# A change to a kernel

A Trainium2 kernel in raw Bass. Each change is traced through the code before it is run; then its result is given, and at the end why.

## The inputs

From the reference program:

~~~python
D_MODEL = 2048
BATCH = 1
SEQ = 256
DEPTH = 1
CHUNK = 64
EPS = 1e-6
N_MOD = 9
D_FF = 5632
SSD_D_INNER = 2048
SSD_HEAD_DIM = 64
SSD_HEADS = SSD_D_INNER // SSD_HEAD_DIM
SSD_GROUPS = 8
SSD_STATE = 128
SSD_CONV = 4
SSD_XBC = SSD_D_INNER + 2 * SSD_GROUPS * SSD_STATE
ATT_HEADS = 16
ATT_KV_HEADS = 4
ATT_HEAD_DIM = 128
ATT_WIDTH = ATT_HEADS * ATT_HEAD_DIM
ATT_KV_WIDTH = ATT_KV_HEADS * ATT_HEAD_DIM
IDX_HEADS = 16
IDX_HEAD_DIM = 64
TOPK_MAX = 256
Q_BLOCK = 128
ALIBI_MAX_BIAS = 8.0
N_BRANCH = 2
IN_SPLITS = (SSD_D_INNER, SSD_XBC, SSD_HEADS, ATT_WIDTH, ATT_KV_WIDTH, ATT_KV_WIDTH,
             IDX_HEADS * IDX_HEAD_DIM, IDX_HEAD_DIM, IDX_HEADS, N_BRANCH * D_MODEL)
D_IN_PROJ = sum(IN_SPLITS)
kernel_name = 'hybrid_ssd_dsa_macaron_block'
~~~

The reference program's inputs, by name, type and shape:

~~~text
x: float32 [1, 256, 2048]
c: float32 [1, 2048]
positions: int32 [1, 256]
w_ada: float32 [1, 2048, 18432]
b_ada: float32 [1, 18432]
norm_ffn1: float32 [1, 2048]
ffn1_w1: float32 [1, 2048, 5632]
ffn1_w3: float32 [1, 2048, 5632]
ffn1_w2: float32 [1, 5632, 2048]
norm_mix: float32 [1, 2048]
w_in: float32 [1, 2048, 14448]
ssd_conv_w: float32 [1, 4, 4096]
ssd_conv_b: float32 [1, 4096]
ssd_dt_bias: float32 [1, 32]
ssd_a_log: float32 [1, 32]
ssd_d: float32 [1, 32]
ssd_norm: float32 [1, 2048]
q_norm: float32 [1, 128]
k_norm: float32 [1, 128]
w_br_ssd: float32 [1, 2048, 2048]
w_br_att: float32 [1, 2048, 2048]
w_out: float32 [1, 2048, 2048]
norm_ffn2: float32 [1, 2048]
ffn2_w1: float32 [1, 2048, 5632]
ffn2_w3: float32 [1, 2048, 5632]
ffn2_w2: float32 [1, 5632, 2048]
~~~

## The kernel

This version passes the check below. Parts that the changes do not touch are left out, as marked.

~~~python
from contextlib import ExitStack
import numpy as np
import concourse.bass as bass
from concourse import mybir
F32 = mybir.dt.float32
F32R = mybir.dt.float32r
I32 = mybir.dt.int32
ALU = mybir.AluOpType
ACT = mybir.ActivationFunctionType
AX = mybir.AxisListType
P = 128
T = 256
HALF = T // P
D = 2048
KT = D // P
FF = 5632
NB = 512
FBLK = FF // NB
QB = D // NB
UNIT = 2 * NB
UPB = KT // 2
RAW = 4
SPLIT = 4
# ... lines 24 to 29 left out
ADA_COLS = 1024
# ... lines 31 to 35 left out
ADA_FIRST = 4
ADA_SHARE = (1, 4, 7)
N_SHARE = len(ADA_SHARE)
ADA_PEELED = (0, 2)
ADA_TRIP = 2
# ... lines 41 to 49 left out
ADA_MERGE = ADA_MIX + ADA_MIXED
# ... lines 51 to 87 left out
def build(nc, x, c, positions, w_ada, b_ada, norm_ffn1, ffn1_w1, ffn1_w3, ffn1_w2, norm_mix, w_in,
# ... lines 89 to 95 left out
    def region(size):
        at = base[0]
# ... lines 98 to 101 left out
    w_hi = place("w_hi", region(SPLIT * UNIT * 4), [SPLIT, UNIT], F32R)
    w_lo = place("w_lo", region(SPLIT * UNIT * 4), [SPLIT, UNIT], F32R)
# ... lines 104 to 110 left out
    vecT = place("vecT", region(114 * 4), [114])
# ... lines 112 to 170 left out
    c_row = place("c_row", at_temp + 39 * KB + 64, [P])
# ... lines 172 to 225 left out
    gates = (gate_ffn, gate_mix, gate_ffn)
# ... lines 227 to 237 left out
    h_dram = nc.dram_tensor("h_spill", (P, HALF, D), F32).ap()
    psum = ctx.enter_context(nc.psum_tensor("psum", [P, 8, NB], F32))
    def sem(name):
        return ctx.enter_context(nc.semaphore(name))
    raw_in = [sem(f"raw_in{k}") for k in range(RAW)]
    hi_ready = sem("hi_ready")
    split_ready = sem("split_ready")
    unit_done = sem("unit_done")
# ... lines 246 to 252 left out
    fold_step = sem("fold_step")
    fold_summed = sem("fold_summed")
    ada_summed = sem("ada_summed")
# ... lines 256 to 263 stand in the diff
    cols_ready = sem("cols_ready")
    cact_ready = sem("cact_ready")
    squares = sem("squares")
# ... lines 267 to 295 left out
    gate_turned = sem("gate_turned")
    gate_copied = sem("gate_copied")
    gate_out = sem("gate_out")
# ... lines 299 to 304 stand in the diff
    pair_read = [sem("pair_read0"), sem("pair_read1")]
    pos_in = sem("pos_in")
# ... lines 307 to 313 stand in the diff
    xs_blocked = sem("xs_blocked")
    xs_stored = sem("xs_stored")
    xs_moved = sem("xs_moved")
# ... lines 317 to 353 left out
    dist_ready = sem("dist_ready")
    sq_ready = sem("sq_ready")
    head_sums = sem("head_sums")
# ... lines 357 to 365 stand in the diff
    logits_ready = sem("logits_ready")
    exp_done = sem("exp_done")
    inv_ready = sem("inv_ready")
# ... lines 369 to 387 left out
    MIX = FFN_UNITS
    FRONT = MIX + 2 * UPB
    FRONT_COLS = SSD_H + G0 - KI0
    FRONT_KT = KT // 2
    FRONT_UNITS = range(FRONT, FRONT + 2)
# ... lines 393 to 420 left out
    SET_START = (0, 16, 32, 48, 64)
# ... lines 422 to 444 left out
    ADDED = [(0, at_unit["w3", 1, 5], 4), (1, at_unit["w1", 2, 5], 4), (0, at_unit["w3", 1, 7], 4),
# ... lines 446 to 479 left out
    def early_source(n):
# ... lines 481 to 484 left out
        return rows_cols(w1 if w == "w1" else w3, 2 * P * u, slice(block * NB, (block + 1) * NB))
# ... lines 486 to 489 left out
    BLOCK = 3 * UPB
    SECOND = 2 * UPB
    PEELED = (len(EARLY), FIRST + SECOND + BLOCK)
# ... lines 493 to 498 stand in the diff
        return w[row:row + 2 * P, cols].rearrange("(k p) n -> p k n", p=P)
    def blocked(o):
        f, i = divmod(o.n0, FBLK)
# ... lines 502 to 507 left out
        before = sum(1 for i in range(o.n0) if not blocked(At(i)))
        return At(before) if blocked(o) else o + (before - o.n0)
    def span(start, size):
        return slice(start, start + size) if isinstance(start, int) else bass.ds(start, size)
    def ffn_sources(f, first, i):
        w1, w3, w2 = ffn_w[f]
        if first:
            cols = (slice(0, NB), slice(0, NB), slice(NB, 2 * NB))
            return [rows_cols((w1, w3, w1)[w], 2 * P * j, cols[w]) for w, j in FIRST_ORDER]
        w2_rows = w2[span(i * NB, NB), :]
        cols = span((i + 1) * NB, NB)
# ... lines 519 to 526 left out
        cols = slice((FBLK - 1) * NB, FBLK * NB)
# ... lines 528 to 543 left out
    def ada_slot(m):
        first, merge, ffn2 = ADA_FIRST * KT, ADA_MERGE * KT, ADA_FFN2 * KT
# ... lines 546 to 553 left out
        before = landed + ((ffn2 - merge) // 2 if slot >= 2 else 0)
# ... lines 555 to 572 left out
    def ada_unit_after(where, w):
        if where in (0, 1):
            at = [ada_at(where, i) for i in range(ADA_PEELED[where] * KT)]
        elif where == "trip":
            at = [i * 5 // 4 for i in range(ADA_TRIP * KT)]
        elif where == "merge":
            at = [1 + 2 * i for i in range(KT)]
        else:
            at = [1 + i * 7 // 4 for i in range(KT)]
        return at.index(w) if w in at else None
# ... lines 583 to 592 left out
    BATCHES = ((ADA_FIRST, ADA_MIX), (ADA_MIX, ADA_FFN2), (ADA_FFN2, N_ADA))
# ... lines 594 to 606 left out
    def by_bands(half, src=aT_raw):
# ... lines 608 to 610 left out
    def _(sp):
        def load_unit(n, source):
            s = n.slot(RAW)
            if n.n0 >= RAW:
                sp.wait_ge(split_ready, n.count(plus=1 - RAW))
            sp.dma_start(as2(raw[:, s, :]), source).then_inc(raw_in[s], 16)
        def load_ada(m, source):
            slot, _, free = ada_slot(m)
            if free is not None:
                sp.wait_ge(ada_used, free)
            sp.dma_start(ada_row(slot), source).then_inc(ada_in[slot], 16)
        sp.dma_start(h[:], x[0].rearrange("(s p) d -> p s d", p=P)).then_inc(x_in, 16)
        for u in range(LATE[0]):
            if u < RAW:
                sp.wait_ge(ada_used, ada_own(FIRST_UNITS_AFTER[u]))
            load_unit(At(u), early_source(u))
        for f in range(2):
# ... lines 628 to 632 left out
            for u, source in enumerate(peeled):
# ... lines 634 to 636 left out
                if i is not None:
                    e, k = divmod(i, KT)
                    e += (ADA_FIRST, ADA_FFN2)[f]
                    if f and i == 0:
                        sp.wait_ge(unit_done, n)
# ... lines 642 to 659 left out
            for n in range(MIX, M0):
                for g in range(GROUPS):
                    if n == ssd_start[g] - 2:
                        if g == 0:
                            sp.wait_ge(cum_stored, 16)
                        if g >= 2:
                            sp.wait_ge(seg_ready, g - 1)
                        sp.dma_start(cum_spread[:, g % 2], cum_dram[4 * g:4 * g + 4, :].rearrange("(o r) n -> o r n", o=1)
                                     .broadcast_to((P, 4, T))).then_inc(cum_in[g % 2], 16)
                if n in FRONT_UNITS:
# ... lines 670 to 672 left out
                    sp.wait_ge(split_ready, n + 1 - RAW)
# ... lines 674 to 684 left out
            sp.wait_ge(o_done, HEADS)
            with sp.Fori(0, QB - 2) as trip:
                for u, source in enumerate(merge_sources(1, trip)):
# ... lines 688 to 691 left out
            gate_cols = [slice(base + (QB - 1) * NB, base + QB * NB) for base in (G0, G0 + D)]
            last = slice((QB - 1) * NB, QB * NB)
            quarter = {b: ffn_w2_sources(w_out[0][b * NB:(b + 1) * NB, :]) for b in (QB - 2, QB - 1)}
            closing = (block_sources(w_in[0], gate_cols[0]) + block_sources(w_in[0], gate_cols[1])
                       + block_sources(w_br_ssd[0], last) + block_sources(w_br_att[0], last)
                       + [quarter[b][2 * q + k] for b, q in MIX_CLOSING for k in range(2)])
            for u, source in enumerate(closing):
# ... lines 699 to 702 left out
        for q in range(QB):
            cols = slice(q * NB, (q + 1) * NB)
            to = out[0].rearrange("(s p) d -> p s d", p=P)[:, :, cols]
            if q < QB - 1:
# ... lines 707 to 716 stand in the diff
        nc.gpsimd.memset(upper[:], 1.0).then_inc(consts, 1)
        nc.gpsimd.memset(ones[:], 1.0).then_inc(consts, 1)
        nc.gpsimd.memset(mhalf[:], -0.5).then_inc(consts, 1)
# ... lines 720 to 731 left out
        def inverse_root(dst, mid, src, size, signal):
            nc.gpsimd.tensor_scalar(mid, src, 1.0 / size, EPS, ALU.mult, ALU.add).then_inc(mean_ready, 1)
# ... lines 734 to 745 left out
        def load_first(m):
# ... lines 747 to 759 left out
            for r, source in enumerate(sources):
                size = ADA_COLS // len(sources)
                dst = ada_row(slot)[:, r * size:(r + 1) * size].rearrange("p (c n) -> p c n", c=2)
                pool.dma_start(dst, source).then_inc(first_in[slot], 16)
        def move_merged(b):
# ... lines 765 to 767 left out
            for to in range(BANDS):
                pool.dma_start(mT_raw[32 * to:32 * (to + 1)],
                               act_dram[:, to, :].rearrange("(b c) n -> c b n", b=BANDS)).then_inc(merged_moved, 16)
        def bands_to(dst, src, moved):
            for to in range(BANDS):
                pool.dma_start(dst[32 * to:32 * (to + 1)], src[:, to, :].rearrange("(b c) n -> c b n", b=BANDS)).then_inc(moved, 16)
        def move_act(o):
# ... lines 775 to 778 left out
            for to in range(BANDS):
                pool.dma_start(aT_raw[32 * to:32 * (to + 1)],
                               act_dram[:, to, :].rearrange("(b c) n -> c b n", b=BANDS)).then_inc(act_moved, 16)
# ... lines 782 to 795 left out
        for n in range(MIX, M1):
# ... lines 797 to 813 left out
            for i, b in enumerate([at_block["k"]] + [at_block["q"] + j for j in range(4)]):
# ... lines 815 to 826 left out
    @block.scalar
    def _(act):
        done = [0]
# ... lines 830 to 836 stand in the diff
                         (ssd_conv_b, 32), (q_norm, 1), (k_norm, 1)):
            rows(vecs[row:row + count, :], v[0].rearrange("(r n) -> r n", n=P))
            row += count
# ... lines 840 to 846 left out
        def cast(n):
            act.wait_ge(raw_in[n.slot(RAW)], n.count(each=RAW, plus=1) * 16)
            if n.n0 >= SPLIT:
                act.wait_ge(unit_done, n.count(plus=1 - SPLIT))
            size = UNIT
            if n.per == 0 and n.n0 in FRONT_UNITS:
                act.wait_ge(front_in[n.n0 - FRONT], 16)
                size = FRONT_KT * FRONT_COLS
            nc.scalar.activation(w_hi[:, n.slot(SPLIT), 0:size], raw[:, n.slot(RAW), 0:size], ACT.Copy).then_inc(hi_ready, 1)
# ... lines 856 to 867 left out
        def square(f, q):
            cols = slice(q * NB, (q + 1) * NB)
            for half in range(HALF):
                if f and q == QB - 1:
                    act.wait_ge(half_ready, f) if half == 0 else act.wait_ge(h_ready, f * QB)
# ... lines 873 to 926 left out
        def keep(i):
            act.wait_ge(unit_done, KEPT_TO[i] + 1)
# ... lines 929 to 933 left out
        def silu(o, bank=0):
            act.wait_ge(prod_ready, o.count()) if o.n0 else None
            nc.scalar.activation(silu_a[:], psum[:, bank:bank + HALF, :], ACT.Silu).then_inc(silu_ready, 1)
        def moved_hi(o, n):
            act.wait_ge(act_moved, moves(o).count(plus=1) * 16 * BANDS)
            act.wait_ge(unit_done, n.count())
# ... lines 940 to 942 left out
        def act_hi(o, bank=4, dst=aT_hi):
# ... lines 944 to 946 left out
        def early():
            for n in range(SPLIT, len(EARLY)):
# ... lines 949 to 957 left out
                if n - 3 == at_unit["w1", 0, 7]:
                    act.wait_ge(unit_done, n - 2)
# ... lines 960 to 963 left out
                if n - 3 == at_unit["w1", 1, 7]:
                    act.wait_ge(unit_done, n - 2)
# ... lines 966 to 969 left out
        def ffn(f):
# ... lines 971 to 974 left out
            else:
                cast_units(n0 + W1_DONE + LAG)
                act.wait_ge(unit_done, n0 + W1_DONE)
                silu(At(o0))
            def second(n, o):
                for u in range(SECOND):
                    cast_units(n.n0 + u + 1)
                    if u == 4:
                        act.wait_ge(unit_done, n.n0)
# ... lines 984 to 986 left out
            def hidden(n, o):
                for u in range(BLOCK):
# ... lines 989 to 996 left out
                    if u == UPB - 1 + LAG:
                        act.wait_ge(unit_done, (n + UPB).count())
# ... lines 999 to 1008 left out
            for u in range(2 * UPB):
# ... lines 1010 to 1014 left out
                if u == UPB - 1 + LAG:
                    act.wait_ge(unit_done, n + UPB)
# ... lines 1017 to 1026 left out
        def close_tail(f, n):
            cast_units(n + 12)
            for q in range(QB):
                if q < QB - 1:
                    act.wait_ge(h_ready, (f - 1) * QB + q + 1)
                square(f, q)
                if f == 1 and q == QB - 1:
                    act.dma_start(h_dram, h[:]).then_inc(h_spilled, 16)
# ... lines 1035 to 1048 left out
        def conv_in(b):
            act.wait_ge(unit_done, end[b])
# ... lines 1051 to 1077 left out
        def conv_silu(b):
# ... lines 1079 to 1081 left out
            first = 0 if kind[b] == "xs" else 4 * i
            nc.scalar.activation(dst[:, first:first + 4, :], conv[:], ACT.Silu).then_inc(conv_out, 1)
# ... lines 1084 to 1095 left out
        def z_out(b):
            i = WBLOCKS[b][1]
            act.wait_ge(unit_done, end[b])
# ... lines 1099 to 1101 left out
        def front_copy():
            act.wait_ge(unit_done, FRONT_END)
# ... lines 1104 to 1116 left out
        def qi_out(b):
            i = WBLOCKS[b][1]
            act.wait_ge(unit_done, end[b])
# ... lines 1120 to 1122 left out
            ins.then_inc(pair_read[b % 2], 1)
        def v_out(b):
            act.wait_ge(unit_done, end[b])
# ... lines 1126 to 1132 stand in the diff
                act.wait_ge(head_sums, i)
            for half in range(HALF):
                ins = nc.scalar.activation(sq[:, half, :], psum[:, pair(b) + half, :], ACT.Square)
            ins.then_inc(sq_ready, 1)
        def k_out():
            act.wait_ge(head_turned, 1)
            act.wait_ge(h_spilled, 16)
            for j in range(2):
                ins = nc.scalar.activation(kT_hi[:, 2 * j:2 * j + 2, :], psum[:, 5 + j, :].rearrange("p (k t) -> p k t", k=2),
                                           ACT.Copy, scale=vecT[:, 113:114])
            ins.then_inc(head_ready, 1)
        def q_out(i, j):
            act.wait_ge(head_turned, 1 + 2 * i + j + 1)
            act.wait_ge(q_scale_ready, 1)
            nc.scalar.activation(qT_hi[:, 2 * j:2 * j + 2, :], psum[:, 7, :].rearrange("p (k t) -> p k t", k=2),
                                 ACT.Copy, scale=q_scale[:, 0:1]).then_inc(head_ready, 1)
# ... lines 1149 to 1193 left out
        def gate_out(n, b, which):
            act.wait_ge(unit_done, n.count())
# ... lines 1196 to 1211 left out
        def mixer():
# ... lines 1213 to 1286 left out
                    gate_out(At(M2 + UPB), b, 0)
                if u == 18:
                    gate_out(At(M2 + 2 * UPB), b, 1)
# ... lines 1290 to 1296 stand in the diff
        norm_first()
        ffn(0)
        norm(1)
# ... lines 1300 to 1303 left out
    def _(dve):
        done = [0]
        def sub(n):
            dve.wait_ge(hi_ready, n.count(plus=1))
            size = FRONT_KT * FRONT_COLS if n.per == 0 and n.n0 in FRONT_UNITS else UNIT
            nc.vector.tensor_tensor(w_lo[:, n.slot(SPLIT), 0:size], raw[:, n.slot(RAW), 0:size],
                                    w_hi[:, n.slot(SPLIT), 0:size], ALU.subtract).then_inc(split_ready, 1)
        def sub_units(upto):
            while done[0] < upto:
                sub(At(done[0]))
                done[0] += 1
        def ada_add(m, k):
# ... lines 1316 to 1323 left out
            else:
                dve.wait_ge(ada_used, m.count())
                nc.vector.scalar_tensor_tensor(out=acc[:], in0=src, scalar=cact[:, k:k + 1], in1=acc[:],
                                               op0=ALU.mult, op1=ALU.add).then_inc(ada_used, 1)
        def ada_acc_of(e):
            return ada_acc[e.n0 % 2 if ADA_FIRST <= e.n0 < ADA_MIX or e.n0 >= ADA_FFN2 else 0]
        def fold(e, which=range(ADA_COLS // FOLD_COLS)):
# ... lines 1331 to 1333 left out
            at = e + -BATCHES[i][0]
            where = fold_s[:, at.n0, :] if e.per == 0 else fold_s[:, bass.ds(at.trip * at.per + at.n0, 1), :]
            dve.wait_ge(ada_used, At((e.n0 + 1) * KT, e.per * KT, e.trip).count())
            for c in which:
# ... lines 1338 to 1342 left out
                nc.vector.tensor_reduce(dst, fold_tmp[:].rearrange("p (b r) -> p b r", r=FOLD), AX.X, ALU.add).then_inc(fold_step, 1)
        def mods_out(i, bank):
            e, last = BATCHES[i]
            cols = slice(8 * e, 8 * last)
            dve.wait_ge(fold_summed, i + 1)
            nc.vector.tensor_tensor(modT[:, cols], psum[:, bank, 0:8 * (last - e)], badaT[:, cols],
                                    ALU.add).then_inc(mod_ready, last - e)
        def mod_first(e):
# ... lines 1351 to 1354 left out
            nc.vector.tensor_tensor(both(modT), psum[:, 4 + e % 2, 0:2 * count].rearrange("p (c k) -> p c k", c=2),
                                    both(badaT), ALU.add).then_inc(mod_ready, 1)
            dve.wait_ge(mod_ready, e + 1)
            part = slice(tile, tile + count)
# ... lines 1359 to 1374 stand in the diff
            dve.wait_ge(pos_ready, 1)
            nc.vector.tensor_scalar(pos_row[:], pos_row[:], 6, None, ALU.arith_shift_right)
            nc.vector.tensor_scalar(pos_col[:], pos_col[:], 6, None, ALU.arith_shift_right).then_inc(pos_ready, 1)
# ... lines 1378 to 1380 left out
        def sum_squares(f):
            dve.wait_ge(squares, QB * (f + 1))
            nc.vector.tensor_reduce(row_sums[:], ssum[:], AX.X, ALU.add).then_inc(sums_ready, 1)
        dve.wait_ge(cact_ready, 1)
        def ada_first(m):
# ... lines 1386 to 1395 left out
            size = ADA_COLS // each
# ... lines 1397 to 1430 left out
        def lo(f, j):
# ... lines 1432 to 1462 left out
        def plain_shift():
            dve.wait_ge(shift_hi, 1)
            nc.vector.tensor_tensor(xu_lo[:, :, SHIFT], twice(modT[:, mod_cols(3)]), xu_hi[:, :, SHIFT],
                                    ALU.subtract).then_inc(shift_lo, 1)
        def plain_lo(j):
            dve.wait_ge(uhi_ready, j + 1)
            nc.vector.tensor_tensor(xu_lo[:, 2 * j:2 * j + 2, 0:T], xT_raw[:, 2 * j:2 * j + 2, :],
                                    xu_hi[:, 2 * j:2 * j + 2, 0:T], ALU.subtract).then_inc(ulo_ready, 1)
# ... lines 1471 to 1473 left out
        def plain_scale():
            dve.wait_ge(unit_done, end[0])
# ... lines 1476 to 1490 left out
        def norm(f):
            first = (0, MIX, ffn_base[1])[f]
# ... lines 1493 to 1495 left out
            nc.vector.tensor_scalar(rbase[:], row_sums[:], 1.0 / D, EPS, ALU.mult, ALU.add).then_inc(row_mean, 1)
# ... lines 1497 to 1517 left out
        def prod(o, n, bank=2):
            dve.wait_ge(unit_done, n.count())
# ... lines 1520 to 1534 left out
        def act_lo(o, bank=4, hi=aT_hi, lo=aT_lo):
            dve.wait_ge(ahi_ready, o.count(plus=1))
            nc.vector.tensor_tensor(lo[:], psum[:, bank:bank + 2, :].rearrange("p b (k t) -> p (b k) t", k=2),
                                    hi[:], ALU.subtract).then_inc(alo_ready, 1)
        def y_add(o, q, n, banks=(6, 4, 6, 4)):
            bank = banks[q]
            dve.wait_ge(unit_done, n.count())
# ... lines 1542 to 1546 left out
            nc.vector.tensor_tensor(y[:, :, cols], psum[:, bank:bank + HALF, :], y[:, :, cols], ALU.add).then_inc(y_added, 1)
        def add_kept(count):
            i, last, bank = ADDED[count]
            dve.wait_ge(unit_done, last + 1)
# ... lines 1551 to 1553 left out
            nc.vector.tensor_tensor(kept(i), psum[:, bank:bank + HALF, :], kept(i), ALU.add).then_inc(part_added, 1)
# ... lines 1555 to 1577 left out
        def ffn(f):
# ... lines 1579 to 1662 left out
            sub_units(n + 2)
            prod(At(o + 1), At(n))
            sub_units(n + 4)
# ... lines 1666 to 1669 left out
            sub_units(n + 10)
            close_all(2 * f, n, adds, 0.5)
        def close_all(k, n, adds, factor):
            gates_done[0] = k * (QB + 1)
            for q in range(2):
# ... lines 1675 to 1680 stand in the diff
            if k == 0:
                plain_shift()
                for j in range(3):
                    plain_lo(j)
                sub_units(MIX + 2)
                plain_lo(3)
                sub_units(MIX + 3)
            close_quarter(k, n, adds, factor)
            if k == 0:
                plain_lo(4)
                sub_units(MIX + 4)
                plain_lo(5)
        gates_done = [0]
        def gate_of(k, q):
            return gates[k][:, q:q + 1, :].broadcast_to((P, HALF, NB))
        def gate_step(k, q, factor):
            cols = slice(q * NB, (q + 1) * NB)
            nc.vector.scalar_tensor_tensor(out=y[:, :, cols], in0=gate_of(k, q), scalar=factor, in1=y[:, :, cols],
                                           op0=ALU.mult, op1=ALU.mult).then_inc(gated, 1)
            gates_done[0] += 1
            dve.wait_ge(gated, gates_done[0])
            return nc.vector.tensor_tensor(h[:, :, cols], h[:, :, cols], y[:, :, cols], ALU.add)
        def gate_quarter(k, n, adds, q, factor):
            y_add(At(adds + q), q, At(n + (6, 8, 12)[q]), CLOSING_BANK)
# ... lines 1705 to 1717 stand in the diff
            bank = CLOSING_BANK[q]
            dve.wait_ge(unit_done, n + 2 * UPB)
            dve.wait_ge(gated, gates_done[0])
            for half in range(HALF):
                ins = nc.vector.scalar_tensor_tensor(out=y[:, half, cols], in0=gates[k][:, q, :], scalar=factor,
                                                     in1=psum[:, bank + half, :], op0=ALU.mult, op1=ALU.mult)
                ins.then_inc(last_gated, 1) if half == 0 else ins.then_inc(y_added, 1)
            dve.wait_ge(last_gated, k + 1)
            nc.vector.tensor_tensor(h[:, 0, cols], h[:, 0, cols], y[:, 0, cols], ALU.add).then_inc(half_ready, 1)
            dve.wait_ge(y_added, adds + q + 1)
            nc.vector.tensor_tensor(h[:, 1, cols], h[:, 1, cols], y[:, 1, cols], ALU.add).then_inc(h_ready, 1)
        def pair(b):
            return 2 * (b % 2)
        def conv_tap(b, j):
# ... lines 1732 to 1735 left out
            for k in range(4):
# ... lines 1737 to 1739 left out
                nc.vector.scalar_tensor_tensor(out=conv[:, k, :], in0=padded[:, b % 2, k, j:j + T],
                                               scalar=convT[:, col:col + 1], in1=conv[:, k, :],
                                               op0=ALU.mult, op1=ALU.add).then_inc(taps, 1)
        def xs_bands(b):
            i = WBLOCKS[b][1]
            dve.wait_ge(conv_out, b + 1)
            dve.wait_ge(h_spilled, 16)
# ... lines 1747 to 1784 left out
        def cum_out():
# ... lines 1786 to 1789 left out
            nc.vector.tensor_tensor(acum[:, 2, :], psum[:, 4, 64:96], acum[:, 0, :], ALU.add).then_inc(acum_ready, 1)
# ... lines 1791 to 1822 left out
        def ssd_gate(g):
# ... lines 1824 to 1834 left out
            nc.vector.tensor_tensor(yg2[:], psum[:, 7, :].rearrange("p (s n) -> p s n", s=2), yg[:], ALU.add).then_inc(y_step, 1)
            dve.wait_ge(y_step, 4 * g + 3)
            nc.vector.tensor_tensor(yg2[:, 1, :], yg2[:, 1, :], y_far[:].rearrange("p k d -> p (k d)"), ALU.add).then_inc(y_step, 1)
# ... lines 1838 to 1849 left out
        def y_lo_out(g):
            dve.wait_ge(y_hi, g + 1)
            for k in range(2):
                for half in range(HALF):
                    ins = nc.vector.scalar_tensor_tensor(out=y_tokens(yT_lo, 2 * g + k)[:, half], in0=y_bands(k)[:, half],
                                                         scalar=vecT[:, 64 + 2 * g + k:65 + 2 * g + k],
                                                         in1=y_tokens(yT_hi, 2 * g + k)[:, half],
                                                         op0=ALU.mult, op1=ALU.subtract)
            ins.then_inc(y_lo, 1)
        def head_sum(i):
            dve.wait_ge(sq_ready, i + 1)
            nc.vector.tensor_reduce(h_sum[:], sq[:].rearrange("p s (k d) -> p (s k) d", d=HD), AX.X, ALU.add).then_inc(head_sums, 1)
        def head_norm(i, b):
# ... lines 1863 to 1865 left out
            for half in range(HALF):
                r = h_rstd[:, 4 * half:4 * half + 4].rearrange("p (k o) -> p k o", o=1).broadcast_to((P, 4, HD))
                ins = nc.vector.tensor_tensor(qn[:, half, :].rearrange("p (k d) -> p k d", k=4),
# ... lines 1869 to 1888 stand in the diff
                                    ALU.subtract).then_inc(p_lo_ready, 1)
        def index_add(j):
            dve.wait_ge(rel_ready, j + 1)
            for e in range(2):
                for half in range(HALF):
# ... lines 1894 to 1897 left out
                    else:
                        dve.wait_ge(score_step, i - 1)
                        ins = nc.vector.scalar_tensor_tensor(out=score[:, half, :], in0=rel[:, e, half, :],
                                                             scalar=wi[:, half, head:head + 1], in1=score[:, half, :],
                                                             op0=ALU.mult, op1=ALU.add)
# ... lines 1903 to 1930 left out
        def top_out():
# ... lines 1932 to 1935 left out
            nc.vector.tensor_tensor(dist[:], dist[:], score[:], ALU.add).then_inc(dist_ready, 1)
        def logits_out(a):
# ... lines 1938 to 1943 left out
            nc.vector.scalar_tensor_tensor(out=probs[:, a % 2], in0=dist[:], scalar=-slope,
                                           in1=psum[:, 5, :].rearrange("p (s t) -> p s t", s=2),
                                           op0=ALU.mult, op1=ALU.add).then_inc(logit_step, 1)
# ... lines 1947 to 1955 left out
        def o_lo_out(a):
            dve.wait_ge(o_hi, a + 1)
            nc.vector.tensor_tensor(oT_lo[:, a, :], psum[:, 4, 0:T], oT_hi[:, a, :], ALU.subtract).then_inc(o_lo, 1)
        def merge_ssd(n, b):
            dve.wait_ge(unit_done, n.count())
# ... lines 1961 to 1964 left out
        def merge_att(n, b):
            dve.wait_ge(unit_done, n.count())
# ... lines 1967 to 1972 left out
            nc.vector.tensor_tensor(sg0[:], sg0[:], sg1[:], ALU.add).then_inc(merged, 1)
# ... lines 1974 to 1990 left out
        def mixer():
            for n in range(MIX, M1):
# ... lines 1993 to 2032 left out
                if n == s + 2:
                    admit()
                if n - s in ROUNDS_AT:
# ... lines 2036 to 2042 stand in the diff
                        logits_out(a)
                    if n == att_slot[a] + 4:
                        probs_norm(a)
# ... lines 2046 to 2105 left out
    def _(pe):
        def turn(dst, src, rows_=P):
            return nc.tensor.transpose(dst, src, ident[0:rows_, 0:rows_])
        def unit(n, hi, lo, kt, bank, first, last):
            pe.wait_ge(split_ready, n.count(plus=1))
            s = n.slot(SPLIT)
            for half in range(HALF):
                toks = slice(half * P, (half + 1) * P)
                for k in range(2):
                    whi, wlo = w_hi[:, s, k * NB:(k + 1) * NB], w_lo[:, s, k * NB:(k + 1) * NB]
                    o = psum[:, bank + half, :]
                    a, b = first and k == 0, last and k == 1
                    nc.tensor.matmul(o, hi[:, kt + k, toks], whi, start=a, stop=False)
# ... lines 2119 to 2124 stand in the diff
            pe.wait_ge(fold_w_ready, P // FOLD + 1)
            pe.wait_ge(fold_step, 1 + 2 * (ADA_COLS // FOLD_COLS) * (last - ADA_FIRST))
            for g in range(P // FOLD):
# ... lines 2128 to 2131 left out
        def turn_act(o, bank=4):
            pe.wait_ge(prod_ready, o.count(plus=1))
            for k in range(4):
                for half in range(HALF):
                    ins = turn(psum[:, bank + k // 2, (k % 2) * T + half * P:(k % 2) * T + (half + 1) * P],
# ... lines 2137 to 2141 left out
        def share(m):
            e = set_of(m)
            i = m - SET_START[e]
            first = m == min(a for a in ADA_SHARE if set_of(a) == e)
            if first:
# ... lines 2147 to 2150 left out
            for j in range(8):
                ins = nc.tensor.matmul(psum[:, 4 + e % 2, j:j + 1], ada_row(slot)[:, j * P:(j + 1) * P], cact[:, i:i + 1],
                                       start=first and j == 0, stop=False, skip_group_check=True)
            ins.then_inc(ada_taken, 1)
        def warm_up(count):
            pe.wait_ge(x_in, 16)
            for _ in range(count):
# ... lines 2158 to 2164 stand in the diff
        turn(psum[:, 0, 128:256], convs[:])
        turn(psum[:, 0, 256:384], badas[:, 0, :])
        turn(psum[:, 0, 384:400], badas[0:16, 1, :], 16).then_inc(rows_turned, 1)
        def turn_x(f, j, src):
            bank = turn_bank(f, j)
            for k in range(2):
                for half in range(HALF):
                    ins = turn(psum[:, bank, k * T + half * P:k * T + (half + 1) * P],
                               src[:, half, (2 * j + k) * P:(2 * j + k + 1) * P])
            ins.then_inc(xn_turned, 1)
        def sum_first(e):
            last = SET_START[e + 1]
            count = SET_TILES[e][1]
            pe.wait_ge(ada_used, last if e == SETS - 1 else ada_own(last))
# ... lines 2179 to 2181 left out
            for j in range(8):
                at = j % (2 * count)
                ins = nc.tensor.matmul(psum[:, 4 + e % 2, at:at + 1], ada_acc[e % 2][:, j * P:(j + 1) * P], ones[:, 0:1],
# ... lines 2185 to 2199 left out
        def turn_h(f, j):
            pe.wait_ge(h_ready, (f - 1) * QB + j // 2 + 1)
# ... lines 2202 to 2222 left out
        def early():
            pe.wait_ge(staged, UPB)
            for n, (w, block, u) in enumerate(EARLY):
# ... lines 2226 to 2237 left out
                first, last = early_ends(n)
# ... lines 2239 to 2280 left out
        def ffn(f):
# ... lines 2282 to 2348 left out
            for i, (block, q) in enumerate(CLOSING):
                last = block == FBLK - 1
                hi, lo = (aT2_hi, aT2_lo) if last else (aT_hi, aT_lo)
# ... lines 2352 to 2360 left out
                if q >= 2 and not last:
                    pe.wait_ge(y_added, adds + q - 1)
                for k in range(2):
                    if f == 0 and 10 <= 2 * i + k < 14:
# ... lines 2365 to 2370 stand in the diff
                        turn_gate((2, 8)[f], GATE_BANK[2 * f])
        def fm_unit(n, kt, bank, first, last):
            pe.wait_ge(split_ready, n + 1)
            s = n % SPLIT
            for j in range(4):
                o = psum[:, bank + j // 2, (j % 2) * T:(j % 2 + 1) * T]
                for k in range(2):
                    cols = slice(k * NB + j * P, k * NB + (j + 1) * P)
                    a, b = first and k == 0 and j % 2 == 0, last and k == 1
                    nc.tensor.matmul(o, w_hi[:, s, cols], xT_hi[:, kt + k, :], start=a, stop=False, skip_group_check=True)
                    nc.tensor.matmul(o, w_hi[:, s, cols], xT_lo[:, kt + k, :], start=False, stop=False, skip_group_check=True)
                    ins = nc.tensor.matmul(o, w_lo[:, s, cols], xT_hi[:, kt + k, :], start=False, stop=b, skip_group_check=True)
            ins.then_inc(unit_done, 1)
        def plain_unit(n, kt, first, last):
            pe.wait_ge(split_ready, n + 1)
            s = n % SPLIT
            wide = slice(0, T + 2)
# ... lines 2388 to 2395 left out
            ins.then_inc(unit_done, 1)
        def front_unit(n):
            pe.wait_ge(split_ready, n + 1)
# ... lines 2399 to 2406 left out
            ins.then_inc(unit_done, 1)
        def turn_gate(chunk, bank):
            turn(psum[0:KT, bank, 0:P], modT[:, mod_cols(chunk)]).then_inc(gate_turned, 1)
        def plain(o, a, b, first=True, last=True):
# ... lines 2411 to 2436 left out
        def index(j):
# ... lines 2438 to 2444 left out
            for half in range(HALF):
                for e in range(2):
                    rows = slice(64 * e, 64 * e + 64)
                    ins = plain(psum[:, 5 + e, half * T:(half + 1) * T], qiT[rows, j, half * P:(half + 1) * P], kiT[rows, :])
            ins.then_inc(index_done, 1)
        def turn_heads(heads, bank):
            for i, k in enumerate(heads):
                for half in range(HALF):
                    ins = turn(psum[:, bank, i * T + half * P:i * T + (half + 1) * P], qn[:, half, k * HD:(k + 1) * HD])
# ... lines 2454 to 2456 left out
            pe.wait_ge(rel_ready, 8)
            turn_heads((0, 1), 5)
            turn_heads((2, 3), 6).then_inc(head_turned, 1)
# ... lines 2460 to 2476 stand in the diff
                plain(o, qT_hi[:, m, toks], kT_hi[:, g, :], True, False)
                plain(o, qT_hi[:, m, toks], kT_lo[:, g, :], False, False)
                ins = plain(o, qT_lo[:, m, toks], kT_hi[:, g, :], False, True)
            ins.then_inc(logits_done, 1)
        def turn_probs(a):
# ... lines 2482 to 2484 left out
            for k in range(2):
                for half in range(HALF):
                    ins = turn(psum[:, 6, k * T + half * P:k * T + (half + 1) * P], probs[:, a % 2, half, k * P:(k + 1) * P])
# ... lines 2488 to 2517 left out
        def mixer():
# ... lines 2519 to 2592 left out
            for i, (b, q) in enumerate(MIX_CLOSING):
                last = b == QB - 1
                hi, lo = (mT2_hi, mT2_lo) if last else (mT_hi, mT_lo)
# ... lines 2596 to 2613 left out
        def merge_unit(n, part, u, reads):
# ... lines 2615 to 2620 left out
            hi, lo = ((xT_hi, xT_lo), (xT_hi, xT_lo), (yT_hi, yT_lo), (oT_hi, oT_lo))[part]
# ... lines 2622 to 2659 left out
~~~

## The check

Each version is built for the chip and then run in the instruction-level simulator with its race detector on. The run must end, and the outputs must be finite and agree with the reference within bounds. A version can fail by a data race, a semaphore race, a deadlock, NaN or inf, wrong values, a read of memory that it has not written, or a refusal by the build. The simulator fills memory that was never written with NaN and refuses most reads of bytes that still belong to an earlier tile. The race detector takes semaphore waits and drains, with what follows from them, as order. Queue order serves between TensorE's matmuls and transposes, except in the row-tile case below; on another engine it does not order a compute instruction's write after an earlier compute instruction's read, whatever the distance. It also counts as data races, when nothing orders them, two engines on one PSUM bank and 32-partition quadrant, reads included; two matmuls from different row tiles of one tiling mode into one bank and quadrant; and two Pool instructions in which different Q7 cores both read or both write the same 16 partitions, the cores being counted from each operand's start partition. A wait on an engine's compute instruction covers its earlier compute instructions. Most reads of SBUF or PSUM bytes last written under another tensor's name are refused, padding included.

## Change 1, to the kernel above

~~~diff
--- before.py
+++ after.py
@@ -256,8 +256,6 @@
     mod_ready = sem("mod_ready")
     rows_in = sem("rows_in")
     c_in = sem("c_in")
-    c_turned = sem("c_turned")
-    c_ready = sem("c_ready")
     x_in = sem("x_in")
     consts = sem("consts")
     rows_turned = sem("rows_turned")
@@ -299,6 +297,7 @@
     gate_ready = sem("gate_ready")
     gated = sem("gated")
     last_gated = sem("last_gated")
+    piece_done = sem("piece_done")
     half_ready = sem("half_ready")
     h_ready = sem("h_ready")
     stored = sem("stored")
@@ -307,7 +306,6 @@
     pos_ready = sem("pos_ready")
     q_scale_ready = sem("q_scale_ready")
     h_spilled = sem("h_spilled")
-    h_loaded = sem("h_loaded")
     pads = sem("pads")
     taps = sem("taps")
     conv_out = sem("conv_out")
@@ -357,9 +355,7 @@
     head_rstd = sem("head_rstd")
     head_turned = sem("head_turned")
     head_ready = sem("head_ready")
-    k_lo_ready = sem("k_lo_ready")
-    q_lo_ready = sem("q_lo_ready")
-    v_hi_ready = sem("v_hi_ready")
+    head_lo = sem("head_lo")
     p_lo_ready = sem("p_lo_ready")
     logits_done = sem("logits_done")
     logit_step = sem("logit_step")
@@ -493,6 +489,7 @@
     BODY = 2 * BLOCK
     CLOSING = [(9, 0), (9, 1), (10, 0), (10, 1), (9, 2), (10, 2), (9, 3), (10, 3)]
     CLOSING_BANK = (6, 4, 6, 4)
+    PIECES_OUT = ((0, 0, NB), (1, 0, NB // 2), (1, NB // 2, NB // 2))
     MIX_CLOSING = [(o - FBLK + QB, q) for o, q in CLOSING]
     mod_cols = lambda chunk: slice(chunk * KT, (chunk + 1) * KT)
     def rows_cols(w, row, cols):
@@ -707,10 +704,10 @@
                 sp.wait_ge(h_ready, 2 * QB + q + 1)
                 sp.dma_start(to, h[:, :, cols]).then_inc(stored, 16)
                 continue
-            for half in range(HALF):
-                sp.wait_ge(half_ready, 3) if half == 0 else sp.wait_ge(h_ready, 3 * QB)
-                sp.dma_start(to[:, half, :], h[:, half, cols]).then_inc(stored, 16)
-        sp.wait_ge(stored, 16 * (QB + 1))
+            for i, (half, at, size) in enumerate(PIECES_OUT):
+                sp.wait_ge(half_ready, 3 + i)
+                sp.dma_start(to[:, half, at:at + size], h[:, half, q * NB + at:q * NB + at + size]).then_inc(stored, 16)
+        sp.wait_ge(stored, 16 * (QB + 2))
     @block.gpsimd
     def _(pool):
         nc.gpsimd.memset(ident[:], 0.0).then_inc(consts, 1)
@@ -830,7 +827,7 @@
         def rows(dst, src):
             act.dma_start(dst, src).then_inc(rows_in, 16)
         act.dma_start(c_row[0:KT, :], c[0].rearrange("(r n) -> r n", n=P)).then_inc(c_in, 16)
-        act.wait_ge(c_ready, 1)
+        act.wait_ge(cols_ready, 1)
         nc.scalar.activation(cact[:], vecT[:, 0:KT], ACT.Silu).then_inc(cact_ready, 1)
         row = 0
         for v, count in ((c, 16), (norm_ffn1, 16), (norm_mix, 16), (norm_ffn2, 16), (ssd_norm, 16),
@@ -1126,7 +1123,7 @@
             act.wait_ge(h_spilled, 16)
             for half in range(HALF):
                 ins = nc.scalar.activation(vt_hi[:, half, :], psum[:, pair(b) + half, :], ACT.Copy)
-            ins.then_inc(v_hi_ready, 1)
+            ins.then_inc(head_ready, 1)
         def head_squares(i, b):
             act.wait_ge(unit_done, end[b])
             if i:
@@ -1290,7 +1287,7 @@
             n = M2 + 4 * UPB
             cast_units(n + 5)
             merged_hi(mT2_hi, 0)
-            act.dma_start(h[:], h_dram).then_inc(h_loaded, 16)
+            act.dma_start(h[:], h_dram).then_inc(h_spilled, 16)
             cast_units(n + 6)
             gate_copy(1)
             close_tail(2, n)
@@ -1359,16 +1356,16 @@
             nc.vector.scalar_tensor_tensor(out=scale_col[:, part], in0=modT[:, mod_cols(1)][:, part], scalar=1.0,
                                            in1=vecT[:, KT:2 * KT][:, part], op0=ALU.add, op1=ALU.mult).then_inc(scale_ready, 1)
         nc.vector.memset(fold_tmp[:], 0.0).then_inc(fold_step, 1)
-        dve.wait_ge(c_turned, 1)
-        nc.vector.tensor_copy(vecT[:, 0:KT], psum[:, 1, 0:KT]).then_inc(c_ready, 1)
+        dve.wait_ge(rows_turned, 1)
+        nc.vector.tensor_copy(vecT[:, 0:KT], psum[:, 1, 0:KT]).then_inc(cols_ready, 1)
         def columns():
-            dve.wait_ge(rows_turned, 1)
+            dve.wait_ge(rows_turned, 2)
             nc.vector.tensor_copy(vecT[:, KT:114], psum[:, 0, KT:114])
             nc.vector.tensor_copy(convT[:], psum[:, 0, 128:256])
             nc.vector.tensor_copy(badaT[:], psum[:, 0, 256:400]).then_inc(cols_ready, 1)
         def position_rows():
             dve.wait_ge(pos_in, 16 * 5)
-            dve.wait_ge(cols_ready, 1)
+            dve.wait_ge(cols_ready, 2)
             nc.vector.tensor_scalar(q_scale[:], vecT[:, 112:113], float(HD ** -0.5), None, ALU.mult).then_inc(q_scale_ready, 1)
             nc.vector.tensor_copy(key_pos[:], pos_row[:])
             nc.vector.tensor_copy(query_pos[:], pos_col[:]).then_inc(pos_ready, 1)
@@ -1675,6 +1672,11 @@
                 gate_quarter(k, n, adds, q, factor)
                 sub_units(n + 12 + q)
             gate_last(k, adds, factor)
+            if k == 2:
+                sub_units(n + 16)
+                gate_quarter(k, n, adds, 2, factor)
+                last_pieces(n, factor)
+                return
             sub_units(n + 15)
             gate_quarter(k, n, adds, 2, factor)
             sub_units(n + 16)
@@ -1705,13 +1707,24 @@
             if q == 0:
                 dve.wait_ge(gate_ready, 16 * (k + 1))
                 if k == 1:
-                    dve.wait_ge(h_loaded, 16)
+                    dve.wait_ge(h_spilled, 32)
             dve.wait_ge(y_added, adds + q + 1)
             gate_step(k, q, factor).then_inc(h_ready, 1)
         def gate_last(k, adds, factor):
             dve.wait_ge(y_added, adds)
             gate_step(k, QB - 1, factor).then_inc(gated, 1)
             gates_done[0] += 1
+        def last_pieces(n, factor):
+            q = QB - 1
+            dve.wait_ge(gated, gates_done[0])
+            for i, (half, at, size) in enumerate(PIECES_OUT):
+                cols = slice(q * NB + at, q * NB + at + size)
+                dve.wait_ge(piece_done, i + 1)
+                nc.vector.scalar_tensor_tensor(out=y[:, half, cols], in0=gates[2][:, q, at:at + size], scalar=factor,
+                                               in1=psum[:, CLOSING_BANK[q] + half, at:at + size], op0=ALU.mult,
+                                               op1=ALU.mult).then_inc(last_gated, 1)
+                dve.wait_ge(last_gated, 3 + i)
+                nc.vector.tensor_tensor(h[:, half, cols], h[:, half, cols], y[:, half, cols], ALU.add).then_inc(half_ready, 1)
         def close_quarter(k, n, adds, factor):
             q = QB - 1
             cols = slice(q * NB, (q + 1) * NB)
@@ -1869,20 +1882,20 @@
                                               psum[:, pair(b) + half, :].rearrange("p (k d) -> p k d", k=4), r, ALU.mult)
             ins.then_inc(pair_read[b % 2], 1)
         def v_lo(b):
-            dve.wait_ge(v_hi_ready, 1)
+            dve.wait_ge(head_ready, 1)
             nc.vector.tensor_tensor(vt_lo[:], psum[:, pair(b):pair(b) + HALF, :], vt_hi[:], ALU.subtract).then_inc(pair_read[b % 2], 1)
         def k_lo():
-            dve.wait_ge(head_ready, 1)
+            dve.wait_ge(head_ready, 2)
             dve.wait_ge(dist_ready, 1)
             nc.vector.scalar_tensor_tensor(out=kT_lo[:], in0=psum[:, 5:7, :].rearrange("p b (k t) -> p (b k) t", k=2),
                                            scalar=vecT[:, 113:114], in1=kT_hi[:], op0=ALU.mult,
-                                           op1=ALU.subtract).then_inc(k_lo_ready, 1)
+                                           op1=ALU.subtract).then_inc(head_lo, 1)
         def q_lo(i, j):
-            dve.wait_ge(head_ready, 1 + 2 * i + j + 1)
+            dve.wait_ge(head_ready, 2 + 2 * i + j + 1)
             dve.wait_ge(q_scale_ready, 1)
             nc.vector.scalar_tensor_tensor(out=qT_lo[:, 2 * j:2 * j + 2, :], in0=psum[:, 7, :].rearrange("p (k t) -> p k t", k=2),
                                            scalar=q_scale[:, 0:1], in1=qT_hi[:, 2 * j:2 * j + 2, :], op0=ALU.mult,
-                                           op1=ALU.subtract).then_inc(q_lo_ready, 1)
+                                           op1=ALU.subtract).then_inc(head_lo, 1)
         def probs_lo(a):
             dve.wait_ge(pT_ready, a + 1)
             nc.vector.tensor_tensor(pT_lo[:, a % 2], psum[:, 6, :].rearrange("p (k t) -> p k t", k=2), pT_hi[:, a % 2],
@@ -2036,7 +2049,6 @@
                     top_round()
                 if n == s + 14:
                     top_out()
-                if n == s + 15:
                     k_lo()
                 for a in range(HEADS):
                     if n == att_slot[a] + 2:
@@ -2119,6 +2131,19 @@
                     nc.tensor.matmul(o, hi[:, kt + k, toks], wlo, start=False, stop=False)
                     ins = nc.tensor.matmul(o, lo[:, kt + k, toks], whi, start=False, stop=b)
             ins.then_inc(unit_done, 1)
+        def last_unit(n, hi, lo, bank):
+            pe.wait_ge(split_ready, n + 1)
+            s = n % SPLIT
+            for i, (half, at, size) in enumerate(PIECES_OUT):
+                toks = slice(half * P, (half + 1) * P)
+                o = psum[:, bank + half, at:at + size]
+                for k in range(2):
+                    whi = w_hi[:, s, k * NB + at:k * NB + at + size]
+                    wlo = w_lo[:, s, k * NB + at:k * NB + at + size]
+                    nc.tensor.matmul(o, hi[:, 2 + k, toks], whi, start=False, stop=False)
+                    nc.tensor.matmul(o, hi[:, 2 + k, toks], wlo, start=False, stop=False)
+                    ins = nc.tensor.matmul(o, lo[:, 2 + k, toks], whi, start=False, stop=k == 1 and i != 1)
+                ins.then_inc(piece_done, 1)
         def sum_folds(i, bank):
             e, last = BATCHES[i]
             n = last - e
@@ -2158,7 +2183,7 @@
                 nc.tensor.matmul(psum[:, 5, :], ident[:], h[:, 0, 0:NB], start=True, stop=True)
         pe.wait_ge(consts, 6)
         pe.wait_ge(c_in, 16)
-        turn(psum[:, 1, 0:KT], c_row[0:KT, :], KT).then_inc(c_turned, 1)
+        turn(psum[:, 1, 0:KT], c_row[0:KT, :], KT).then_inc(rows_turned, 1)
         share(ADA_SHARE[0])
         pe.wait_ge(rows_in, 16 * 11)
         turn(psum[:, 0, 0:114], vecs[0:114, :], 114)
@@ -2365,6 +2390,9 @@
                         if 2 * i + k == 10:
                             pe.wait_ge(gate_copied, 1)
                         turn_h(1, 2 * i + k - 10)
+                    if f == 1 and 2 * i + k == 2 * UPB - 1:
+                        last_unit(n + 2 * i + k, hi, lo, CLOSING_BANK[q])
+                        continue
                     unit(At(n + 2 * i + k), hi, lo, 2 * k, CLOSING_BANK[q], k == 0 and not last, k == 1 and last)
                     if i == 1 and k == 0:
                         pe.wait_ge(mod_ready, (ADA_MIX, N_ADA)[f])
@@ -2460,17 +2488,15 @@
         def turn_q(b, i, j):
             pe.wait_ge(pair_read[b % 2], b // 2 + 1)
             pe.wait_ge(y_gated, GROUPS)
-            pe.wait_ge(head_ready, 1)
+            pe.wait_ge(head_ready, 2)
             if i or j:
-                pe.wait_ge(q_lo_ready, 2 * i + j)
+                pe.wait_ge(head_lo, 1 + 2 * i + j)
             turn_heads((2 * j, 2 * j + 1), 7).then_inc(head_turned, 1)
         def logits(a):
             g, m = divmod(a, 4)
-            pe.wait_ge(q_lo_ready, 2 * g + m // 2 + 1)
+            pe.wait_ge(head_lo, 1 + 2 * g + m // 2 + 1)
             if a:
                 pe.wait_ge(logits_ready, a)
-            else:
-                pe.wait_ge(k_lo_ready, 1)
             for half in range(HALF):
                 toks = slice(half * P, (half + 1) * P)
                 o = psum[:, 5, half * T:(half + 1) * T]
~~~

### Trace

1. The diff, in its order.
 - `c_turned`, `c_ready`, `h_loaded`, `k_lo_ready`, `q_lo_ready` and `v_hi_ready` go; `piece_done` and `head_lo` come.
 - `PIECES_OUT` is new: (half, column, size) = (0,0,512), (1,0,256), (1,256,256).
 - SP: the last output quarter leaves in three pieces on `half_ready`; the final `stored` count is 16*(QB+2).
 - ACT: waits `cols_ready` 1 for c; `v_out` increments `head_ready`; the reload of `h` increments `h_spilled`.
 - DVE: `rows_turned` 1 then 2; `cols_ready` 1 then 2; `close_all` branches for k == 2 into `last_pieces`; `h_spilled` 32; `head_ready` shifts by one; `head_lo`; `k_lo` moves from n == s+15 to s+14.
 - PE: `last_unit` replaces the last `unit` of f == 1; the first turn increments `rows_turned`; `turn_q` and `logits` use new counts.

2. Start-up merge. `turn(psum[:, 1, 0:KT], c_row...)` makes `rows_turned` 1, and the later turn of `badas[0:16, 1, :]` makes it 2. Both are PE instructions, and the Trainium skill's TensorE page states that matmuls complete in program order, so 1 always means c. DVE's copy of c makes `cols_ready` 1; `columns()` makes it 2 after waiting for `rows_turned` 2. ACT reads `vecT[:, 0:KT]` after 1, which is enough. `position_rows` reads column 112 after 2. Any other `cols_ready` wait would be in lines left out. The printed uses agree.

3. `h_spilled`. The first increment of 16 is the store `act.dma_start(h_dram, h[:])`. The second is the reload. Can the reload's partial increments help a wait for 16? `v_out` and `k_out` on ACT both wait for `h_spilled` 16 before ACT reaches the reload in `mixer`, so the store is whole before the reload is issued. DVE's wait for 32 then means both have landed. This closes.

4. `head_ready`. `v_out`, `k_out` and `q_out` are all ACT increments. `v_lo` at 1 needs `v_out` to stand before `k_out` on ACT; the schedule lines that call them are left out. Given that order, `k_lo` at 2 and `q_lo(0,0)` at 3 match. For i=3, j=1 the wait is 2+6+1+1 = 10, equal to one v, one k and eight q increments.

5. `head_lo`. Could `logits(0)`, waiting for 2, pass on two `q_lo` increments without `k_lo`? `turn_q(b,0,1)` itself waits for `head_lo` 2, so `q_lo(0,1)` cannot happen before both `k_lo` and `q_lo(0,0)`. The count 2 therefore contains `k_lo`. `logits(15)` waits for 1+6+1+1 = 9, the total. `k_lo` waits for `dist_ready`, which `top_out` just before it increments, so that own-engine wait is satisfiable. Whether PE's turn of the k heads precedes what DVE would block at s+14 depends on lines left out; nothing printed shows a cycle.

6. Counts at the close of k == 2. `half_ready` stands at 2 after k = 0 and 1; the pieces make it 3, 4, 5, and SP waits 3, 4, 5. `last_gated` stands at 2; the pieces wait 3, 4, 5. `h_ready` gives 8 + 1, 2, 3 for quarters 0 to 2, and SP waits 9, 10, 11. SP issues three quarters plus three pieces, six DMAs: 16*(4+2) = 96. These agree. The removed increments are the last `y_added` and the last `unit_done`; `gate_quarter` for q = 2 needs only n+12 units.

7. `last_unit` operands. The branch is taken at 2*i+k = 15, so i = 7, k = 1, (block, q) = (10, 3), with `aT2`. The old call had kt = 2*k = 2, so `hi[:, kt + k]` covers 2 and 3; the new one uses `2 + k`, the same. Weight columns k*512+at for `size` are the right parts of slot n % 4. The start flag was never set here in the old call either, since `last` is true. So sums are the same three products. Values are sound.

8. Banks of `last_unit`. `CLOSING_BANK[3]` is 4, and `o = psum[:, bank + half, at:at + size]`.
 - piece 0: bank 4, columns 0 to 511.
 - piece 1: bank 5, columns 0 to 255.
 - piece 2: bank 5, columns 256 to 511.
 
 Each piece ends with `ins.then_inc(piece_done, 1)`, and PE goes straight on to the next piece: no wait stands inside the loop after `split_ready`.

9. DVE beside it. At i = 0 it waits for `piece_done` 1 and reads bank 4 while PE writes bank 5: different banks, clean. At i = 1 it runs `dve.wait_ge(piece_done, i + 1)`, that is 2, then reads `psum[:, CLOSING_BANK[q] + half, at:at + size]`, bank 5 columns 0 to 255, all 128 partitions. Piece 2's six matmuls into bank 5, columns 256 to 511, all four quadrants, are ordered only by `piece_done` 3, which this read does not await. Do disjoint columns excuse it? No: the Trainium skill's PSUM page says a TensorE write and a VectorE read of one bank and quadrant collide even at disjoint columns, and the check counts this as a race.

10. Could another wait order the two? DVE's read follows `gated`, `piece_done` 1, `last_gated` 3 and its own add from piece 0, then `piece_done` 2. None comes from after piece 2 on PE. In the other direction PE awaits nothing from DVE. Nor does `half_ready`, which only SP and later readers use here. The accesses stay unordered on every schedule.

11. Weighing. The semaphore merges close on printed lines, save the orders left out in steps 4 and 5. The bank 5 conflict between piece 2's matmuls and DVE's read of piece 1 rests wholly on printed lines. The two partial-bank pieces give finite, right sums, so the expected failure is the race report, a PSUM bank conflict in the last quarter.

Verdict before the run: it fails with a data race (chance of passing: 4 in 100).

### Result

The version failed with a data race.

~~~text
PsumBankConflict: PSUM bank conflict (core 0): DVE READ(psum) and the earlier PE WRITE(psum) both use PSUM bank 5, partitions 0-31, and nothing orders them: the earlier instruction is PE instruction #11885 and engine DVE is only synchronized with PE instructions through #11879.
Prior Instruction I-22457 :  PE Matmult out=[dt.float32@psum_set+2816:[[4096, 128], [1, 256]]] in=[dt.float32r@w_hi_50_set+1792:[[4096, 128], [1, 256]], dt.float32r@aT2_lo_114_set+896:[[1024, 128], [1, 128]]] start_tensor_calc=False stop_tensor_calc=True tile_size=(128, 128) tile_position=(0, 0)  update:S[piece_done]++1
Current Instruction I-11291 : DVE TensorScalarPtr wait:S[piece_done]>=2 out=[dt.float32@y_56_set+3584:[[4096, 128], [1, 256]]] in=[dt.float32@gate_ffn_168_set+1536:[[2048, 128], [1, 256]], 0.5, dt.float32@psum_set+2560:[[4096, 128], [1, 256]]] op0=AluOpType.mult reverse0=False op1=AluOpType.mult reverse1=False apply_transpose=False is_tensor_scalar_addr=False is_scalar_tensor_tensor=True is_tensor_tensor_scan=False negate_second_output=False  update:S[last_gated]++1
~~~

## Trying a fix

Step 9 found this fault. DVE I-11291 carries S[piece_done]>=2, which orders it after PE #11879; PE #11885 (I-22457), piece 2's last matmul, is six later in bank 5. The repair makes piece 1's read await count 3.

~~~diff
--- before.py
+++ after.py
@@ -1720,5 +1720,5 @@
             for i, (half, at, size) in enumerate(PIECES_OUT):
                 cols = slice(q * NB + at, q * NB + at + size)
-                dve.wait_ge(piece_done, i + 1)
+                dve.wait_ge(piece_done, (1, 3, 3)[i])
                 nc.vector.scalar_tensor_tensor(out=y[:, half, cols], in0=gates[2][:, q, at:at + size], scalar=factor,
                                                in1=psum[:, CLOSING_BANK[q] + half, at:at + size], op0=ALU.mult,
~~~

Piece 0 reads bank 4 after count 1, while PE writes only bank 5; both reads of bank 5 now follow all of its matmuls. PE increments piece_done three times and waits for nothing from these reads, so no cycle arises. The three stores and their counts stay. A second fault that the first report hid, in the stores or the stop flags, is possible but unlikely. Chance of passing: 93 in 100.

The patched version passed the check.

The run confirms that with `(1, 3, 3)[i]` no reported conflict is left and that the counts close; the patched version was not run on a chip. The patch cures the fault and adds no more order than pieces sharing bank 5 need. It gives up the overlap of DVE's read of piece 1 with piece 2's matmuls, which would need another bank for piece 2.

## Why change 1 failed

The deciding rule is in the check and on the Trainium skill's PSUM page: two engines on one bank and quadrant conflict, even at disjoint columns. Before the change, `close_quarter` waited for `unit_done` at `n + 2 * UPB`, after every matmul of the closing. A chip would be harmed whenever the two accesses overlap in time: the page reports a collision error and wrong data for the reader. Whether they overlap there was not run.

The trace in hindsight. Steps 8 to 10 decided it, and they hold.

Step 6 is false where it says "The removed increments are the last `y_added` and the last `unit_done`". The k == 2 path also loses the last `h_ready`, which now ends at 11, not 12; SP's printed waits stop at 11, so nothing printed hangs.

Steps 4 and 5 rested partly on schedule lines left out, step 2 on no other `cols_ready` wait standing in such lines, and step 3 on `v_out` and `k_out` being called before the reload. Step 11 names only steps 4 and 5 for this, which leaves out steps 2 and 3. The patched version keeps those merges and passes, which settles these doubts for the check.

To carry over. When a PSUM result is drained in pieces while TensorE still accumulates later pieces, check that every piece being read lies in another bank (or quadrant) than those still being written, or that a wait orders the read and those writes; disjoint columns of one bank and quadrant do not separate the engines.
